# A change to a kernel

A Trainium2 kernel in raw Bass. Each change is traced through the code before it is run; then its result is given, and at the end why.

## The inputs

From the reference program:

~~~python
D_MODEL = 1024
BATCH = 1
SEQ = 256
DEPTH = 2
SSM_GROUP = 16
SSM_GROUPS = 32
SSM_WIDTH = SSM_GROUP * SSM_GROUPS
SSM_STATE = 64
N_HEADS = 8
HEAD_DIM = 64
V_DIM = 2 * HEAD_DIM
QK_WIDTH = N_HEADS * 2 * HEAD_DIM
ATTN_WIDTH = N_HEADS * V_DIM
Q_BLOCK = 128
ROPE_THETA = 10000.0
IN_COLS = SSM_WIDTH + 2 * QK_WIDTH + ATTN_WIDTH + 2 * D_MODEL
SPLITS = [SSM_WIDTH,
          SSM_WIDTH + QK_WIDTH,
          SSM_WIDTH + 2 * QK_WIDTH,
          SSM_WIDTH + 2 * QK_WIDTH + ATTN_WIDTH,
          SSM_WIDTH + 2 * QK_WIDTH + ATTN_WIDTH + D_MODEL]
D_FF = 2816
N_EXPERTS = 8
TOP_K = 2
N_DENSE = (DEPTH + 1) // 2
N_MOE = DEPTH // 2
EPS = 1e-6
SUBLN_EPS = 1e-5
kernel_name = 'hybrid_s5_diffattn_moe_trunk'
~~~

The reference program's inputs, by name, type and shape:

~~~text
x: float32 [1, 256, 1024]
positions: int32 [1, 256]
mix_norm: float32 [2, 1024]
w_in: float32 [2, 1024, 5632]
ssm_lambda_re: float32 [2, 32, 64]
ssm_lambda_im: float32 [2, 32, 64]
ssm_log_dt: float32 [2, 32]
ssm_b_re: float32 [2, 32, 64, 16]
ssm_b_im: float32 [2, 32, 64, 16]
ssm_c_re: float32 [2, 32, 16, 64]
ssm_c_im: float32 [2, 32, 16, 64]
ssm_d: float32 [2, 32, 16]
w_glu: float32 [2, 512, 512]
b_glu: float32 [2, 512]
lambda_q1: float32 [2, 64]
lambda_k1: float32 [2, 64]
lambda_q2: float32 [2, 64]
lambda_k2: float32 [2, 64]
subln: float32 [2, 128]
w_proj_ssm: float32 [2, 512, 1024]
w_proj_attn: float32 [2, 1024, 1024]
w_out: float32 [2, 1024, 1024]
ffn_norm: float32 [2, 1024]
dense_w_gate: float32 [1, 1024, 2816]
dense_w_up: float32 [1, 1024, 2816]
dense_w_down: float32 [1, 2816, 1024]
router_w: float32 [1, 1024, 8]
moe_w_gate: float32 [1, 8, 1024, 2816]
moe_w_up: float32 [1, 8, 1024, 2816]
moe_w_down: float32 [1, 8, 2816, 1024]
final_norm: float32 [1024]
~~~

## The kernel

This version passes the check below. Parts that the changes do not touch are left out, as marked.

~~~python
import math
from contextlib import ExitStack
import numpy as np
import concourse.bass as bass
from concourse import mybir
F32 = mybir.dt.float32
F32R = mybir.dt.float32r
BF16 = mybir.dt.bfloat16
I32 = mybir.dt.int32
U32 = mybir.dt.uint32
ALU = mybir.AluOpType
ACT = mybir.ActivationFunctionType
AX_X = mybir.AxisListType.X
P = 128
SEQ, D, DEPTH = 256, 1024, 2
NT = SEQ // P
KD = D // P
GROUPS, GCH, STATE = 32, 16, 64
PAIRS = GROUPS * STATE // P
SSM_W = GROUPS * GCH
CT = SSM_W // P
LAGS = 4
BLK = SEQ // LAGS
# ... lines 24 to 31 left out
PROLOGUE, FIRST = False, 0
NEG = -1.0e30
MAX_ROUNDS = EXPERTS + 3
# ... lines 35 to 39 left out
SEG = 33
# ... lines 41 to 56 left out
    if i < 20:
        return i // 2, i % 2, 2
    return LATE_SLOTS[i - 20]
BU_AT = {7: 0, 9: 1, 11: 2, 13: 3}
STATES_AT = {s + 1: b for s, b in BU_AT.items()}
Y_AT = {s + 2: b for s, b in BU_AT.items()}
GELU_AT = {s + 3: b for s, b in BU_AT.items()}
# ... lines 64 to 69 stand in the diff
def lam_init(l):
    return 0.8 - 0.6 * math.exp(-0.3 * l)
FFN_SLOTS = [("g", 0), ("u", 0)]
for _j in range(NJ - 1):
    FFN_SLOTS += [("g", _j + 1), ("u", _j + 1), ("d", _j)]
FFN_SLOTS += [("d", NJ - 1)]
FFN_AT = {what: i for i, what in enumerate(FFN_SLOTS)}
NB = 6
ROUND_SLOTS = [(w, 0, h) for w in "gu" for h in range(2)]
ROUND_SLOTS += [("g", 1, 0), ("g", 1, 1), ("u", 1, 0), ("u", 1, 1)]
for _j in range(2, NB - 1):
    ROUND_SLOTS += [("g", _j, 0), ("d", 2 * _j - 4, 0), ("g", _j, 1), ("d", 2 * _j - 3, 0), ("u", _j, 0), ("u", _j, 1)]
ROUND_SLOTS += [("gu", NB - 1, 0), ("gu", NB - 1, 1)] + [("d", _m, 0) for _m in range(2 * NB - 6, NJ)]
ROUND_AT = {what: i for i, what in enumerate(ROUND_SLOTS)}
# ... lines 84 to 90 stand in the diff
ROUND_USES = [ROUND_POS.count(p) for p in range(NR)]
COLUMN_ARRAYS = [
    ("b_glu", DEPTH * CT, lambda a: by_chunk(a["b_glu"][:, SSM_ORDER], CT)),
    ("ssm_d", DEPTH * PAIRS, lambda a: lag_rows(a["ssm_d"])),
    ("lam_re", DEPTH * PAIRS, lambda a: by_chunk(a["ssm_lambda_re"], PAIRS)),
    ("lam_im", DEPTH * PAIRS, lambda a: by_chunk(a["ssm_lambda_im"], PAIRS)),
    ("log_dt", DEPTH * PAIRS, lambda a: np.repeat(a["ssm_log_dt"].reshape(DEPTH, PAIRS, 2).transpose(2, 0, 1), STATE, 0)),
# ... lines 98 to 150 left out
def trunk(nc, t):
    ctx = ExitStack()
    with ctx:
        here = [(nc.sbuf_base + 63) // 64 * 64]
        def at(name, shape, dt, addr):
            return nc.alloc_sbuf_tensor_at(name, list(shape), dt, offset=addr)
# ... lines 157 to 169 left out
        def sem(name):
            return ctx.enter_context(nc.semaphore(name))
# ... lines 172 to 179 left out
        ident = sb("ident", [P, P])
# ... lines 181 to 191 left out
        dlag = column("ssm_d", DEPTH * PAIRS, l=DEPTH)
# ... lines 193 to 215 left out
        lamP = sb("lambda_powers", [P, 2, LAGS + 1, DEPTH * PAIRS])
        lamC = lamP[:, :, 1:LAGS + 1, :]
        gP = sb("zoh_powers", [P, 2, LAGS, DEPTH * PAIRS])
        w4 = sb("block_turn", [P, 2, DEPTH * PAIRS])
        m4 = sb("block_mag", [P, DEPTH * PAIRS])
        delta = sb("delta16", [P, GCH])
# ... lines 222 to 226 left out
        a_rr = room(16384)
        a_att = room(6144)
# ... lines 229 to 234 left out
        xn = at("x_normed", [P, NT, D], F32, a_v)
        uS = at("uT_by_lag", [P, LAGS, CT, BLK], F32, a_u)
        zT = at("zT_by_lag", [P, LAGS, CT, BLK], F32, a_u)
# ... lines 238 to 241 left out
        Ere = at("s5_c_re", [P, PAIRS, LAGS + 1, GCH], F32, a_tab + 16384)
        Ein = at("s5_c_nim", [P, PAIRS, LAGS + 1, GCH], F32, a_tab + 21504)
        Tm = at("s5_direct", [P, PAIRS, LAGS, GCH], F32, a_tab + 26624)
        Dd = at("s5_d_diag", [P, PAIRS, GCH], F32, a_tab + 30720)
# ... lines 246 to 249 left out
        RI = at("s5_r", [P, 2, 4 * BLK], F32, a_rr)
        AB = at("s5_products", [P, 2, 2, 4 * BLK], F32, a_rr + 4096)
        SS = at("s5_states", [P, 2, 2, 4 * BLK], F32, a_rr + 8192)
        dec = at("s5_decay", [P, PAIRS, BLK], F32, a_rr + 12288)
        pw1 = at("setup_tmp1", [P, PAIRS, LAGS, GCH], F32, a_rr)
        pw2 = at("setup_tmp2", [P, PAIRS, LAGS, GCH], F32, a_rr + 4096)
        TS = at("s5_direct_lags", [P, PAIRS, GCH], F32, a_rr + 8192)
        Bl = [at(f"s5_b_powers{l}", [P, 2, PAIRS, LAGS, GCH], F32, (a_q, a_k)[l]) for l in range(DEPTH)]
# ... lines 258 to 260 left out
        glt = at("glu_tanh", [P, CT, SEQ], F32, a_rr)
        ropeA = at("rope_a", [P, 512], F32, a_att)
        ropeB = at("rope_b", [P, 512], F32, a_att + 2048)
        ropeC = at("rope_c", [P, 512], F32, a_att + 4096)
        prob = at("prob", [P, 2, 384], F32, a_att)
        wT = at("attn_wT", [P, 384], F32, a_att + 3072)
        osq = sb("o_square_out", [P, 256])
        osb = at("o_tok", [P, 256], F32, a_att + 4608)
        Braw = at("s5_b_raw", [P, 2, PAIRS, GCH], F32, a_att + 2048)
# ... lines 270 to 280 left out
        whx = [at("w_hi_more0", [P, 1, SLOT], F32R, a_rr), at("w_hi_more1", [P, 1, SLOT], F32R, a_tab + 16384)]
        wlx = [at("w_lo_more0", [P, 1, SLOT], F32R, a_rr + 8192), at("w_lo_more1", [P, 1, SLOT], F32R, a_tab + 24576)]
# ... lines 283 to 285 left out
        S0 = at("select_first", [P, NT, P], F32, a_att)
        S = at("select", [P, NT, P], BF16, a_hT + 12288)
        hs_tok = at("round_rows", [P, D], F32, a_att + 2048)
        ST = at("selectT", [P, SEQ], F32R, a_att + 1024)
# ... lines 290 to 342 left out
        rowh = rt("row_place", [P, NT, NT], U32)
# ... lines 344 to 358 left out
        invf = cols[:, COL_AT["inv_freq"]:COL_AT["inv_freq"] + HD // 2]
        lamp = su("lambda_prod", [P, 2, DEPTH, HD])
        lams = su("lambda_sum", [P, 2, DEPTH])
        lame = su("lambda_exp", [P, 2, DEPTH])
        dtt = su("ssm_dt", [P, DEPTH, PAIRS])
        q1 = su("ssm_q1", [P, DEPTH, PAIRS])
        q2 = su("ssm_q2", [P, DEPTH, PAIRS])
        q3 = su("ssm_q3", [P, DEPTH, PAIRS])
        q4 = su("ssm_q4", [P, DEPTH, PAIRS])
        Craw = at("s5_c_raw", [P, 2, PAIRS, GCH], F32, a_att)
        assert here[0] <= nc.sbuf_usable_end, (here[0], nc.sbuf_usable_end)
        assert mp[0] <= a_tab + 8192 and sp_[0] <= a_k + 8192
        PS = ctx.enter_context(nc.psum_tensor("psum", [P, 8, 512], F32))
        def bank(b):
            return PS[:, b, :]
        s_raw = [sem(f"raw_landed{p}") for p in range(NR)]
        s_hi, s_lo, s_used = sem("w_hi_ready"), sem("w_lo_ready"), sem("w_used")
        s_x0, s_cols, s_c, s_b = sem("x_landed"), sem("columns_landed"), sem("c_landed"), sem("b_landed")
        s_lam = sem("lambda_rows_landed")
        s_gf, s_rw, s_out = sem("final_gain_landed"), sem("router_landed"), sem("out_stored")
        s_pool, s_dve, s_actc = sem("pool_step"), sem("dve_step"), sem("act_step")
# ... lines 380 to 385 stand in the diff
        s_gr, s_xf, s_ft = sem("gain_row_landed"), sem("x_summed"), sem("dense_down_written")
        s_tr, s_thi = sem("tr_written"), sem("tr_hi_taken")
        s_trf = [sem("tr_free_even"), sem("tr_free_odd")]
        s_acc, s_accA, s_accV = sem("acc_written"), sem("acc_taken_act"), sem("acc_taken_dve")
        s_rope = sem("roped")
        s_bu, s_buf, s_rot = sem("bu_written"), sem("bu_taken"), sem("turned_back")
# ... lines 392 to 410 left out
        s_hr, s_hs, s_hl = sem("row_places_ready"), sem("rows_spread"), sem("round_rows_landed")
# ... lines 412 to 424 left out
        def used(seg, i, r=None):
# ... lines 426 to 444 left out
        def nslot(seg, i, r=None):
            return seg * SEG + i if seg < 3 else r * SEG + (3 * SEG + i)
        def by_lag(a):
            return a[:, :, :, :].rearrange("p j c k -> p (c k) j")
        def by_block(a):
            return a[:, :, :].rearrange("p c (k j) -> p (c k) j", j=LAGS)
# ... lines 451 to 473 left out
        def landed(seg, i, r=None):
# ... lines 475 to 480 left out
        def act_split(act, seg, i, r=None, ahead=False):
# ... lines 482 to 499 left out
        def dve_split(dve, seg, i, r=None, ahead=False):
            dve.wait_ge(s_hi, nslot(seg, i + (SEG + 1 if ahead else 1), r))
            h, l_ = split_of(seg, i)
            nc.vector.tensor_tensor(l_, raw_of(seg, i), h.bitcast(F32), ALU.subtract).then_inc(s_lo, 1)
        def split_ahead(split, eng, seg, i):
            if i + AHEAD < SEG:
                split(eng, seg, i + AHEAD)
            elif seg < 2:
                split(eng, seg + 1, i + AHEAD - SEG)
# ... lines 509 to 516 left out
            def do(self, ins):
                ins.then_inc(self.s, 1)
                self.n += 1
            def settle(self):
                if self.r is None:
                    self.eng.wait_ge(self.s, self.n)
                else:
                    self.eng.wait_ge(self.s, self.r * self.per + self.n)
        y_rows = nc.dram_tensor("y_rows", (MAX_ROUNDS, P, D), F32, kind="Internal").ap()
        h_rows = nc.dram_tensor("h_rows", (MAX_ROUNDS, P, D), F32, kind="Internal").ap()
        block = ctx.enter_context(nc.Block())
        @block.sync
        def _(sp):
            stream = t["stream"]
            def load(seg, i, src, r=None, ahead=False):
                if seg < 3:
                    before = seg * SEG + before_in(RAW_POS, i)
                    if before >= 0:
                        sp.wait_ge(s_lo, before + 1)
                elif r is PROLOGUE:
                    sp.wait_ge(s_lo, 3 * SEG + before_in(RAW_POS, i) + 1)
                else:
                    sp.wait_ge(s_lo, nslot(3, before_in(ROUND_POS, i) + (SEG + 1 if ahead else 1), r))
                sp.dma_start(raw_of(seg, i), src).then_inc(landed(seg, i, 0)[0], 16)
            sp.dma_start(x[:, :, :], t["x"].rearrange("(t p) d -> p t d", p=P)).then_inc(s_x0, 16)
            def load_gain(n):
                sp.dma_start(grow[:, :], t["gain_rows"][n:n + 1, :].to_broadcast([P, D])).then_inc(s_gr, 16)
            def load_s5(l):
                sp.dma_start(Braw[:, :, :, :], t["s5_b"][l]).then_inc(s_b, 16)
                sp.dma_start(Craw[:, :, :, :], t["s5_c"][l]).then_inc(s_c, 16)
            def rows(g, q):
                return slice(64 * g + GCH * q, 64 * g + GCH * (q + 1))
            def quad(a, g, d, q):
                return a[rows(g, d), :, :].rearrange("c (t q) k -> c t q k", q=4)[:, :, q, :]
            def u_to_lags(l):
                sp.wait_ge(s_accA, ACCA_L * l + 2)
                for q in range(4):
                    for d in range(LAGS):
                        for g in range(2):
                            sp.dma_start(quad(U4, g, d, q), uS[rows(g, q), LAGS - 1 - d, :, :]).then_inc(s_u4, 16)
            def z_from_lags(l):
                sp.wait_ge(s_yv, QUADS * (l + 1))
                for q in range(4):
# ... lines 560 to 569 stand in the diff
            for seg in range(3):
                for i in range(SEG):
                    load(seg, i, stream[seg * SEG + i])
                    if (seg, i) == (0, 1):
                        load_s5(0)
                    if seg != 1 and i == 28:
                        sp.wait_ge(s_sc, HEADS * (seg // 2 + 1))
                        load_gain(seg + 1)
                    if (seg, i) == (1, 5):
                        sp.wait_ge(s_xn, 8)
# ... lines 580 to 587 stand in the diff
                        z_from_lags(seg // 2)
            def round_src(i, e):
                return stream[bass.ds(e * SEG + (3 * SEG + i), 1), :, :].rearrange("o p n -> (o p) n")
            for i in range(LOADED):
                if i == NRAW:
                    sp.wait_ge(s_m, 4)
                load(3, i, stream[3 * SEG + i], PROLOGUE)
            sp.wait_ge(s_rounds, 1)
            def load_rows(r):
                sp.wait_ge(s_hs, 16 * 2 * NT)
                sp.wait_ge(s_hsw, r * 2 + 2)
                rows_of = h_rows[r + 1] if r is FIRST else h_rows[bass.ds(r + 1, 1), :, :].rearrange("o p d -> (o p) d")
                sp.dma_start(hs_tok[:, :], rows_of).then_inc(s_hl, 16)
            for i in range(LOADED, SEG):
                load(3, i, stream[3 * SEG + i], FIRST)
                if i == ROWS_AT:
                    load_rows(FIRST)
            for i in range(LOADED):
                load(3, i, stream[4 * SEG + i], FIRST, ahead=True)
            sp.wait_ge(s_route, 1)
            rounds = sp.value_load(rI[0:1, 0:1], min_val=EXPERTS, max_val=MAX_ROUNDS)
            def load_round(r, ahead):
                e = sp.value_load(eI[0:1, bass.ds(r, 1)], min_val=0, max_val=EXPERTS - 1)
                for i in range(LOADED, SEG):
                    load(3, i, round_src(i, e), r)
                    if ahead and i == ROWS_AT:
                        load_rows(r)
                if ahead:
                    e = sp.value_load(eI[0:1, bass.ds(r + 1, 1)], min_val=0, max_val=EXPERTS - 1)
# ... lines 617 to 625 left out
        def start_turns(own, l, V=nc.vector):
# ... lines 627 to 631 left out
            own.do(V.tensor_copy(dec[:, :, :], m.to_broadcast([P, PAIRS, BLK])))
            own.settle()
            own.do(V.memset(dec[:, :, 0:1], 0.0))
        def double_turns(own, n, V=nc.vector, scratch=None):
# ... lines 636 to 640 left out
            wr, wi = (tab[:, c, :, n:n + 1].to_broadcast([P, PAIRS, k]) for c in range(2))
# ... lines 642 to 646 left out
            own.do(V.tensor_tensor(T[:, 0], T[:, 0], u, ALU.subtract))
# ... lines 648 to 650 left out
        def _(pool):
            own = Own(pool, s_pool)
            nc.gpsimd.memset(onerow[:, :], 1.0).then_inc(s_one, 1)
            own.do(nc.gpsimd.memset(ident[:, :], 0.0))
            own.do(nc.gpsimd.memset(maskb[:, :], 0.0))
            own.settle()
            own.do(nc.gpsimd.affine_select(out=ident[:, :], in_=ident[:, :], compare_op=ALU.not_equal, fill=1.0,
# ... lines 658 to 662 left out
            nc.gpsimd.tensor_copy(identb[:, :], ident[:, :]).then_inc(s_const, 1)
# ... lines 664 to 710 left out
            G_ = nc.gpsimd
            over_q = lambda a: a.rearrange("p (o e) -> p o e", o=1).to_broadcast([P, NT, 8])
            own.do(G_.tensor_scalar(beyond[:, :, :], placed[:, :, :], float(P), None, ALU.is_gt))
            own.do(G_.tensor_tensor(later[:, :], overc[:, :], iota8[:, :], ALU.subtract))
            own.settle()
            own.do(G_.tensor_scalar(later[:, :], later[:, :], float(EXPERTS - 1), None, ALU.add))
            own.settle()
            own.do(G_.tensor_tensor(at_round[:, :, :], beyond[:, :, :], over_q(later[:, :]), ALU.mult))
            own.do(G_.tensor_scalar(at_row[:, :, :], beyond[:, :, :], -float(P), -1.0, ALU.mult, ALU.add))
            own.settle()
            own.do(G_.tensor_tensor(at_round[:, :, :], at_round[:, :, :], over_q(iota8[:, :]), ALU.add))
            own.do(G_.tensor_tensor(at_row[:, :, :], at_row[:, :, :], placed[:, :, :], ALU.add))
            own.settle()
            own.do(G_.tensor_scalar(beyond[:, :, :], at_round[:, :, :], float(P), None, ALU.mult))
            own.settle()
            own.do(G_.tensor_tensor(at_row[:, :, :], at_row[:, :, :], beyond[:, :, :], ALU.add))
            for c in range(2):
                own.do(G_.tensor_tensor(mine[:, c, 0], over_q(iota8[:, :]), topf[:, :, c:c + 1].to_broadcast([P, NT, 8]), ALU.subtract))
            own.settle()
            for c in range(2):
                own.do(G_.tensor_scalar(mine[:, c, 0], mine[:, c, 0], 0.0, None, ALU.is_equal))
            own.settle()
            for c in range(2):
                own.do(G_.tensor_tensor(mine[:, c, 1], mine[:, c, 0], at_row[:, :, :], ALU.mult))
            own.settle()
            for c in range(2):
                own.do(G_.tensor_tensor(mine[:, c, 0], mine[:, c, 0], at_round[:, :, :], ALU.mult))
            own.settle()
            for n in (4, 2, 1):
                for c in range(2):
                    own.do(G_.tensor_tensor(mine[:, c, :, :, 0:n], mine[:, c, :, :, 0:n], mine[:, c, :, :, n:2 * n], ALU.add))
                own.settle()
# ... lines 743 to 752 stand in the diff
            for k in range(3):
                own.do(nc.gpsimd.tensor_tensor(ohr[:, k, :], ohr[:, k, :], over[:, :], ALU.mult))
            own.do(nc.gpsimd.memset(eF[:, 8:12], 0.0))
            own.do(nc.gpsimd.tensor_copy(eF[:, 0:8], iota8[:, :]))
            for q in range(NT):
                own.do(nc.gpsimd.tensor_scalar(placeR[:, q, 0:8], placed[:, q, :], -1.0, None, ALU.add))
                own.do(nc.gpsimd.tensor_copy(gateR[:, q, 0:8], G[:, q, :]))
            own.settle()
            for k in range(3):
                one = ohr[:, k, :].rearrange("p (o e) -> p o e", o=1).to_broadcast([P, 1 + 2 * NT, 8])
# ... lines 763 to 768 left out
            own.settle()
            own.do(nc.gpsimd.tensor_copy(eF[:, 8:11], picked[:, :, 0]))
            for q in range(NT):
                own.do(nc.gpsimd.tensor_copy(gateR[:, q, 8:11], picked[:, :, 1 + NT + q]))
            for q in range(NT):
                own.do(nc.gpsimd.tensor_scalar(placeR[:, q, 8:11], picked[:, :, 1 + q], -1.0 - P, None, ALU.add))
                own.do(nc.gpsimd.memset(placeR[:, q, 11:12], -1.0))
# ... lines 776 to 781 stand in the diff
            own.settle()
            for c, g_ in enumerate((g1, g2)):
                own.do(G_.tensor_tensor(rowf[:, c, :], rowd[:, :] if c == 0 else rowf[:, 1, :], in_last[:, c, :], ALU.mult))
                own.do(G_.tensor_tensor(wgt[:, c, :], g_[:, :], in_last[:, c, :], ALU.mult))
            own.settle()
            for c, g_ in enumerate((g1, g2)):
                own.do(G_.tensor_tensor(rowf[:, c, :], rowf[:, c, :], mine[:, c, 1, :, 0], ALU.add))
                own.do(G_.tensor_tensor(wgt[:, c, :], g_[:, :], wgt[:, c, :], ALU.subtract))
            own.settle()
            own.settle()
            G_.memset(rowd[:, :], 0.0).then_inc(s_idx, 1)
            pool.wait_ge(s_idx, 2)
            pool.wait_ge(s_hs, 16 * 2 * NT)
            for c in range(2):
                for q in range(NT):
                    if c:
                        pool.wait_ge(s_gadd, q + 1)
                    G_.indirect_dma_start(xn[:, q, :], None, y_rows.rearrange("r p d -> (r p) d"),
                                          bass.IndirectOffsetOnAxis(ap=rowi[:, c, q:q + 1], axis=0)).then_inc(s_g[q], 16)
            norm_power(4)
        @block.scalar
        def _(act):
# ... lines 804 to 806 left out
            act.dma_start(rows_[:, :], t["rows"].to_broadcast([P, 4 * DEPTH * HD])).then_inc(s_lam, 16)
# ... lines 808 to 834 left out
            def setup_taken(l, w, h):
# ... lines 836 to 840 left out
                else:
                    i = nc.scalar.activation(TS[:, :, :].rearrange("p q n -> p (q n)"), b[:, 0:PAIRS * GCH], ACT.Copy)
                i.then_inc(s_trf[n % 2], 1)
            act_split(act, 0, 0)
            for l in range(DEPTH):
# ... lines 846 to 854 left out
                for s in range(SEG):
                    if s == 3:
                        if l:
                            act.wait_ge(s_zt, 16 * 32)
                        for q in range(2):
                            act.wait_ge(s_acc, 2 * B0 + q + 1)
                            nc.scalar.activation(uS[:, :, 2 * q:2 * q + 2, :].rearrange("p i c k -> p i (c k)"),
                                                 bank(q).rearrange("p (n i) -> p i n", i=LAGS), ACT.Copy).then_inc(s_accA, 1)
# ... lines 863 to 903 left out
                    if s < SEG - 1:
                        split_ahead(act_split, act, seg, s)
# ... lines 906 to 957 left out
                if l == 1:
                    act.wait_ge(s_ss, 16)
                    act.dma_start(gfin[:, :], t["final_norm"].rearrange("(o d) -> o d", o=1).to_broadcast([P, D])).then_inc(s_gf, 16)
                if l == 0:
                    split_ahead(act_split, act, seg, SEG - 1)
                    for j in range(NJ):
                        if j < NJ - 1:
                            split_ahead(act_split, act, 1, FFN_AT["g", j + 1] - AHEAD)
                            split_ahead(act_split, act, 1, FFN_AT["u", j + 1] - AHEAD)
# ... lines 967 to 972 left out
                        split_ahead(act_split, act, 1, FFN_AT["d", j] - AHEAD)
                        for buf, n in FILLS[2 * j:2 * j + 2]:
                            act.dma_start((h_rows if buf == "h" else y_rows)[n, :, :].rearrange("p (k c) -> p k c", c=P),
                                          onerow.rearrange("p (o c) -> p o c", o=1).to_broadcast([P, KD, P])).then_inc(s_yz, 16)
# ... lines 977 to 981 left out
                    split_ahead(act_split, act, 1, SEG - 2)
# ... lines 983 to 1002 left out
            def act_round(r, first, last=False):
# ... lines 1004 to 1035 left out
                if not last:
                    act.wait_ge(s_ysh, r * 2 + 4)
                    act.dma_start(y_rows[bass.ds(r, 1), :, :].rearrange("o p d -> (o p) d"), yrow[:, :]).then_inc(s_yw, 16)
# ... lines 1039 to 1050 left out
        def _(dve):
            own = Own(dve, s_dve)
            V = nc.vector
            def times_gain(n, q, c, ready=None):
# ... lines 1055 to 1059 left out
                own.do(V.tensor_tensor(xn[:, q, cs], x[:, q, cs], grow[:, cs], ALU.mult))
            def row_scale(n, q):
                dve.wait_ge(s_rstd, NT * n + q + 1)
                own.settle()
                for c in range(2):
                    cs = slice(c * 512, (c + 1) * 512)
                    V.tensor_scalar(xn[:, q, cs], xn[:, q, cs], rstd[:, q:q + 1], None, ALU.mult).then_inc(s_xn, 1)
# ... lines 1067 to 1094 left out
            def lambdas():
# ... lines 1096 to 1099 left out
                V.tensor_reduce(lams[:, :, :], lamp[:, :, :, :], AX_X, ALU.add).then_inc(s_lams, 1)
            def constants():
                dve.wait_ge(s_lame, 1)
                dve.wait_ge(s_trig, 3)
                own.do(V.tensor_tensor(nlam[:, :], lame[:, 1], lame[:, 0], ALU.subtract))
# ... lines 1105 to 1129 left out
                own.do(V.tensor_tensor(f(q4), f(q2), f(lim), ALU.mult))
                own.do(V.tensor_tensor(f(s5fi), f(q2), f(lre), ALU.mult))
                own.do(V.tensor_tensor(f(q3), f(q1), f(lim), ALU.mult))
                own.settle()
                own.do(V.tensor_tensor(f(s5fr), f(s5fr), f(q4), ALU.add))
                own.do(V.tensor_tensor(f(s5fi), f(s5fi), f(q3), ALU.subtract))
# ... lines 1136 to 1141 stand in the diff
                    own.do(V.tensor_tensor(t2, a[1], b[1], ALU.mult))
                    own.do(V.tensor_tensor(t3, a[0], b[1], ALU.mult))
                    own.do(V.tensor_tensor(t4, a[1], b[0], ALU.mult))
                    own.settle()
                    own.do(V.tensor_tensor(o[0], t1, t2, ALU.subtract))
                    own.do(V.tensor_tensor(o[1], t3, t4, ALU.add))
                t1, t2, t3, t4 = (flat(a) for a in (q1, q2, q3, q4))
                lam = [(lr[:, d], li[:, d]) for d in range(LAGS + 1)]
# ... lines 1150 to 1155 stand in the diff
                cmul((w4[:, 0], w4[:, 1]), w2, w2, t1, t2, t3, t4)
                own.do(V.tensor_tensor(m4[:, :], flat(s5m), flat(s5m), ALU.mult))
                own.settle()
                V.tensor_tensor(m4[:, :], m4[:, :], m4[:, :], ALU.mult).then_inc(s_w4, 1)
                fr, fi = (flat(a).rearrange("p (o n) -> p o n", o=1).to_broadcast([P, LAGS, DEPTH * PAIRS])
                          for a in (s5fr, s5fi))
                tmp = [a[:, 8 * d:8 * d + 8].rearrange("p q d n -> p (q d n)")[:, 0:LAGS * DEPTH * PAIRS]
                       .rearrange("p (d n) -> p d n", d=LAGS) for d in range(2) for a in (pw1, pw2)]
                cmul((gP[:, 0], gP[:, 1]), (lr[:, 0:LAGS], li[:, 0:LAGS]), (fr, fi), *tmp)
                own.settle()
            def b_powers(l, part):
                if part == 0:
                    dve.wait_ge(s_b, 16 * (l + 1))
                ls = slice(l * PAIRS, (l + 1) * PAIRS)
                full = [P, PAIRS, LAGS, GCH]
                br, bi = (Braw[:, c].rearrange("p q (o n) -> p q o n", o=1).to_broadcast(full) for c in range(2))
                gr, gi = (gP[:, c, :, ls].rearrange("p d (q o) -> p q d o", o=1).to_broadcast(full) for c in range(2))
                x1, x2 = pw1[:, :, :, :], pw2[:, :, :, :]
                if part == 0:
                    own.do(V.tensor_tensor(x1, br, gr, ALU.mult))
                    own.do(V.tensor_tensor(x2, bi, gi, ALU.mult))
                    own.settle()
                    V.tensor_tensor(Bl[l][:, 0], x1, x2, ALU.subtract).then_inc(s_bl, 1)
                    dve.wait_ge(s_bl, 2 * l + 1)
                    return
                own.do(V.tensor_tensor(x1, br, gi, ALU.mult))
                own.do(V.tensor_tensor(x2, bi, gr, ALU.mult))
# ... lines 1183 to 1199 stand in the diff
                          for c in range(2))
                if part == 0:
                    own.do(V.tensor_tensor(x1, cr, pr, ALU.mult))
                    own.do(V.tensor_tensor(x2, ci, pi, ALU.mult))
                    own.settle()
                    own.do(V.tensor_tensor(Ere[:, :, 1:LAGS + 1, :], x1, x2, ALU.subtract))
                    own.settle()
                    return
# ... lines 1208 to 1216 stand in the diff
                i = V.scalar_tensor_tensor(dst, src, scale, hi.bitcast(F32), ALU.mult, ALU.subtract)
                if last:
                    i.then_inc(s_trf[n % 2], 1)
            def norm_lo(l, which, g):
                n = TR_AT[l, ("h1", "h2")[which], g]
                q, kh = g // 2, g % 2
                dve.wait_ge(s_thi, thi[0] + (g if which else H1_ORDER.index(g)) + 1)
                at_ = (slice(None), slice(4 * kh, 4 * kh + 4), slice(q * P, (q + 1) * P))
                V.tensor_tensor(hTl[at_], bank(norm_bank(l, which, g)).rearrange("p (k n) -> p k n", n=P), hTh[at_].bitcast(F32),
                                ALU.subtract).then_inc(s_trf[n % 2], 1)
            def rope(l, b, q):
# ... lines 1228 to 1236 left out
                bc3 = lambda a: a.rearrange("p (g f) -> p g f", g=1).to_broadcast([P, 8, 32])
# ... lines 1238 to 1248 left out
            def states(l, b):
# ... lines 1250 to 1253 left out
                turn = [tab[:, c, cs, :].rearrange("p (o q) k -> p o (q k)", o=1).to_broadcast([P, 2, 4 * BLK]) for c in range(2)]
# ... lines 1255 to 1261 left out
                own.do(V.tensor_tensor(RI[:, 1], A[:, 1], B[:, 0], ALU.subtract))
# ... lines 1263 to 1274 left out
                own.do(V.tensor_tensor(SS[:, b % 2, 0], A[:, 0], B[:, 1], ALU.subtract))
# ... lines 1276 to 1295 left out
            for q in range(NT):
                dve.wait_ge(s_rstd, q + 1)
                for c in range(2):
                    cs = slice(c * 512, (c + 1) * 512)
                    V.scalar_tensor_tensor(xn[:, q, cs], x[:, q, cs], rstd[:, q:q + 1], bank(6 + c),
                                           ALU.mult, ALU.mult).then_inc(s_xn, 1)
            dve_split(dve, 0, 0)
            for l in range(DEPTH):
# ... lines 1304 to 1308 left out
                if l == 0:
                    dve_split(dve, seg, 1)
                    lambdas()
                B0 = BLOCK_COUNT * l
                for s in range(SEG):
# ... lines 1314 to 1358 left out
                    if 0 <= s - 15 < HEADS:
                        h = s - 15
                        dve.wait_ge(s_sc, HEADS * l + h + 1)
                        own.do(V.tensor_reduce(mx[:, 0:2], PS[:, 2:4, 256:384], AX_X, ALU.max))
                        own.do(V.tensor_reduce(mx[:, 2:4], PS[:, 2:4, 0:256], AX_X, ALU.max))
# ... lines 1364 to 1367 left out
                        dve.wait_ge(s_ors, HEADS * l + h + 1)
                        for q in range(NT):
                            i = V.tensor_scalar(osb[:, q * P:(q + 1) * P], osb[:, q * P:(q + 1) * P], ors[:, q:q + 1],
                                                None, ALU.mult)
                        i.then_inc(s_on, 1)
                    if s == Z_LANDED_AT:
# ... lines 1374 to 1389 stand in the diff
                        rope(l, (s - 2) // 2, 0)
                    if s in (5, 7, 9, 11):
                        rope(l, (s - 3) // 2, 1)
                    if s == 23:
                        dve.wait_ge(s_ygh, 2 * (l + 1))
                        V.scalar_tensor_tensor(by_block(ySl), by_lag(zT), 0.25, by_block(ySh).bitcast(F32), ALU.mult,
                                               ALU.subtract).then_inc(s_ygl, 1)
# ... lines 1397 to 1402 left out
                                  hTh[:, 2 * g:2 * g + 2, :].rearrange("p k n -> p (k n)"), 0.5, n)
                    if s in (25, 26, 27, 29):
                        out_block(l, {25: PS0, 26: PS0 + 1, 27: PA0, 29: PA0 + 1}[s])
                    if s in (27, 29):
                        cs = slice(0, 512) if s == 27 else slice(512, 1024)
                        dve.wait_ge(s_accV, accv[0])
# ... lines 1409 to 1416 stand in the diff
                def summed(q, c):
                    out_block(l, WO0 + c, [q])
                    return s_accV, accv[0]
                n = 2 * l + 1
                if l:
                    dve_split(dve, 3, 0, PROLOGUE)
                    dve.wait_ge(s_rwh, 1)
                    V.tensor_tensor(rwl, rw[:, :, :], rwh.bitcast(F32), ALU.subtract).then_inc(s_rwl, 1)
# ... lines 1425 to 1440 left out
                if l == 0:
                    split_ahead(dve_split, dve, seg, SEG - 1)
                    for j in range(NJ):
                        if j < NJ - 1:
                            split_ahead(dve_split, dve, 1, FFN_AT["g", j + 1] - AHEAD)
                            split_ahead(dve_split, dve, 1, FFN_AT["u", j + 1] - AHEAD)
                        dve.wait_ge(s_sg, j + 1)
                        dve.wait_ge(s_gu, j + 1)
                        if j:
                            dve.wait_ge(s_alo, j)
                        V.tensor_tensor(act_t[:, :], sg[:, :], bank(gate_bank(j) + 1), ALU.mult).then_inc(s_act, 1)
# ... lines 1452 to 1457 stand in the diff
                            start_turns(own, 1)
                            own.settle()
                        if 4 <= j < 10:
                            turns(DOUBLINGS[j - 4:j - 3])
                        thi[0] += 1
                        dve.wait_ge(s_thi, thi[0])
                        V.tensor_tensor(aTl[:, j % 2].rearrange("p k n -> p (k n)"), act_t[:, :],
                                        aTh[:, j % 2].rearrange("p k n -> p (k n)").bitcast(F32),
                                        ALU.subtract).then_inc(s_alo, 1)
                    split_ahead(dve_split, dve, 1, SEG - 2)
# ... lines 1468 to 1483 left out
                    dve_split(dve, 2, 1)
# ... lines 1485 to 1511 left out
            V.tensor_tensor(ex2[:, :], top[:, :, 1], top[:, :, 0], ALU.subtract).then_inc(s_lg, 1)
            own.settle()
            dve.wait_ge(s_const, 2)
            spread = lambda a: a.rearrange("p (t o) -> p t o", o=1).to_broadcast([P, NT, 8])
            eights = iota8[:, :].rearrange("p (o e) -> p o e", o=1).to_broadcast([P, NT, 8])
            own.do(V.tensor_tensor(oh1[:, :, :], eights, topf[:, :, 0:1].to_broadcast([P, NT, 8]), ALU.is_equal))
            own.do(V.tensor_tensor(oh2[:, :, :], eights, topf[:, :, 1:2].to_broadcast([P, NT, 8]), ALU.is_equal))
# ... lines 1519 to 1550 left out
            def hs_lo(g):
                V.tensor_tensor(hsl[:, 4 * g:4 * g + 4, :].rearrange("p k n -> p (k n)"), bank(2 + g),
                                hsh[:, 4 * g:4 * g + 4, :].rearrange("p k n -> p (k n)").bitcast(F32),
                                ALU.subtract).then_inc(s_hsf, 1)
            dve_split(dve, 3, 1, PROLOGUE)
# ... lines 1556 to 1558 left out
            dve_split(dve, 3, 2, PROLOGUE)
# ... lines 1560 to 1568 left out
            def add_rows(c):
                for q in range(NT):
# ... lines 1571 to 1573 left out
                    V.scalar_tensor_tensor(x[:, q, :], xn[:, q, :], wgt[:, c, q:q + 1], x[:, q, :], ALU.mult, ALU.add).then_inc(s_gadd, 1)
            THI0 = thi[0]
            def dve_round(r, first, last=False):
# ... lines 1577 to 1582 left out
                def act_lo(j):
                    t, n = hi_taken(f"act{j}"), block_width(j)
                    V.tensor_tensor(bTl[:, j % 2, 0:n // P].rearrange("p k n -> p (k n)"), bank(4 + t % 2)[:, 0:n],
                                    bTh[:, j % 2, 0:n // P].rearrange("p k n -> p (k n)").bitcast(F32),
                                    ALU.subtract).then_inc(s_trf[t % 2], 1)
                for i in range(SEG):
# ... lines 1589 to 1604 left out
                    if not last or i + RAHEAD < SEG:
                        round_split(dve_split, dve, i, r)
                    if last and i == 4:
                        own.do(V.tensor_copy(gcol[:, :], gateR[:, :, bass.ds(r, 1)].rearrange("p t o -> p (t o)")))
                    if i in (7, 13, 19, 25):
                        act_lo((i - 7) // 6)
                    if last and i == SEG // 2:
                        own.do(V.tensor_copy(pcol[:, :], placeR[:, :, bass.ds(r, 1)].rearrange("p t o -> p (t o)")))
# ... lines 1613 to 1621 left out
                for c in range(2 if last else 0):
                    dve.wait_ge(s_ysh, r * 2 + (2 + c + 1))
                    V.tensor_tensor(ysl[:, c * 512:(c + 1) * 512], bank(c), ysh[:, c * 512:(c + 1) * 512].bitcast(F32),
                                    ALU.subtract).then_inc(s_ysl, 1)
# ... lines 1626 to 1642 left out
        def _(pe):
# ... lines 1644 to 1656 left out
            def transposes(dst, srcs):
                for k, s in enumerate(srcs):
                    i = nc.tensor.transpose(dst[:, k * P:(k + 1) * P], s, ident[:, :])
# ... lines 1660 to 1663 left out
            def to_T(l, name, n, groups=range(4)):
                for g in groups:
                    q, kh = g // 2, g % 2
                    b = tr_bank(TR_AT[l, name, g]) if n else bank(norm_bank(0, 0, g))
                    pe.wait_ge(s_xn, 4 * n + (g + 1 if n or g % 2 == 0 else 4))
                    transposes(b, [xn[:, q, k * P:(k + 1) * P] for k in range(4 * kh, 4 * kh + 4)])
            def setup(l, w, h):
# ... lines 1671 to 1677 stand in the diff
                        for r in halves:
                            i = mm(b[r, k * STATE:(k + 1) * STATE],
                                   Bl[l][r, h // 2, 8 * (h % 2) + k, :, :].rearrange("p d n -> p (d n)"), ident[r, r],
                                   start=(k == 0), stop=(k == 7))
                else:
                    for p in range(PAIRS):
                        for c, E in enumerate((Ere, Ein)):
                            for r in halves:
                                mm(b[r, p * GCH:(p + 1) * GCH], Bl[l][r, c, p, :, :].rearrange("p d n -> p (d n)"), E[r, p, 0, :],
                                   start=(p == 0 and c == 0), stop=False)
                    for r in halves:
                        i = mm(b[r, 0:PAIRS * GCH], ident[r, r], Dd[r, :, :].rearrange("p q n -> p (q n)"), start=False, stop=True)
                i.then_inc(s_tr, 1)
            def between(l, todo):
                for what, h in todo:
# ... lines 1693 to 1749 left out
                    elif what == "y":
# ... lines 1751 to 1756 left out
                        for k in range(4):
                            p = 4 * h + k
                            S = SS[:, h % 2, :, k * BLK:(k + 1) * BLK]
                            for g in range(2):
# ... lines 1761 to 1763 left out
                                mm(o[:, 1:BLK], Ere[r, p, 1:LAGS + 1, :].rearrange("p d n -> p (d n)"), S[r, 0, 0:BLK - 1], start=False, stop=False)
                                i = mm(o[:, 1:BLK], Ein[r, p, 1:LAGS + 1, :].rearrange("p d n -> p (d n)"), S[r, 1, 0:BLK - 1], start=False, stop=(k == 3))
# ... lines 1766 to 1781 left out
            for l in range(DEPTH):
# ... lines 1783 to 1789 left out
                for s in range(SEG - 2):
# ... lines 1791 to 1811 left out
                    pe.wait_ge(s_lo, nslot(seg, s) + 1)
# ... lines 1813 to 1856 left out
                for q in range(NT):
                    for s in (SEG - 2, SEG - 1):
# ... lines 1859 to 1861 left out
                        pe.wait_ge(s_lo, nslot(seg, s) + 1)
# ... lines 1863 to 1878 left out
                if l == 0:
                    def gate_up2(j):
                        for n, what in enumerate("gu"):
# ... lines 1882 to 1884 left out
                            pe.wait_ge(s_lo, nslot(1, i_) + 1)
# ... lines 1886 to 1896 left out
                    for j in range(NJ):
# ... lines 1898 to 1903 left out
                        pe.wait_ge(s_lo, nslot(1, i_) + 1)
# ... lines 1905 to 1930 left out
            for q in range(NT):
                i = nc.tensor.transpose(b[:, q * 16:(q + 1) * 16], lgT[0:2 * EXPERTS, q * P:(q + 1) * P],
                                        ident[0:2 * EXPERTS, 0:2 * EXPERTS])
# ... lines 1934 to 1942 left out
            def turn_rows(g):
                for k in range(4):
                    i = nc.tensor.transpose(bank(2 + g)[:, k * P:(k + 1) * P], hs_tok[:, (4 * g + k) * P:(4 * g + k + 1) * P], ident[:, :])
# ... lines 1946 to 1948 left out
            for g in range(2):
                for kk in range(4):
                    k = 4 * g + kk
                    for q in range(NT):
                        i = mm(bank(2 + g)[:, kk * P:(kk + 1) * P], xn[:, q, k * P:(k + 1) * P], S0[:, q, :],
# ... lines 1954 to 1974 left out
            def pe_round(r, last=False):
                def up(i):
# ... lines 1977 to 1987 left out
                    pe.wait_ge(s_lo, nslot(3, i, r) + 1)
# ... lines 1989 to 1998 left out
                def down(i):
# ... lines 2000 to 2003 left out
                    pe.wait_ge(s_lo, nslot(3, i, r) + 1)
# ... lines 2005 to 2044 left out
SSM_ORDER = np.arange(SSM_W).reshape(CT, 4, 2, GCH).transpose(0, 2, 1, 3).reshape(-1)
def lag_rows(d):
    rows = np.zeros((2, LAGS, GCH, DEPTH, PAIRS), d.dtype)
    rows[:, 0] = d.reshape(DEPTH, PAIRS, 2, GCH).transpose(2, 3, 0, 1)
# ... lines 2049 to 2085 left out
INPUTS = {
# ... lines 2087 to 2090 left out
    "s5_b": lambda a: np.stack([a[n].reshape(DEPTH, PAIRS, 2, STATE, GCH).transpose(0, 2, 3, 1, 4)
                                .reshape(DEPTH, P, PAIRS, GCH) for n in ("ssm_b_re", "ssm_b_im")], 2),
    "s5_c": lambda a: np.stack([a[n].reshape(DEPTH, PAIRS, 2, GCH, STATE).transpose(0, 2, 4, 1, 3)
                                .reshape(DEPTH, P, PAIRS, GCH) for n in ("ssm_c_re", "ssm_c_im")], 2),
# ... lines 2095 to 2113 left out
~~~

## The check

Each version is built for the chip and then run in the instruction-level simulator with its race detector on. The run must end, and the outputs must be finite and agree with the reference within bounds. A version can fail by a data race, a semaphore race, a deadlock, NaN or inf, wrong values, a read of memory that it has not written, or a refusal by the build. The simulator fills memory that was never written with NaN and refuses most reads of bytes that still belong to an earlier tile.

## Change 1, to the kernel above

~~~diff
--- before.py
+++ after.py
@@ -64,6 +64,7 @@
 Z_LANDED_AT = 19
 SETUP_MID = {5: [("bT", 2), ("bT", 3)]}
 SETUP_TAIL = {4: [("bT", 0), ("bT", 1)], 5: [("tT", 0)]}
+SHIFT_AT = {26: (0, 1), 27: (2,), 28: (3,)}
 FFN_SETUP = {4: ([("bT", 0), ("bT", 1)], [("bT", 2), ("bT", 3)]), 6: ([("tT", 0)], [])}
 def block_column(b):
     return (b - PS0 if b < PA0 else b - PA0 if b < WO0 else b - WO0) * 512
@@ -84,7 +85,8 @@
 LAST_UP = [ROUND_AT["u" if j < NB - 1 else "gu", j, 1] for j in range(NB)]
 SCATTERS = [(0, 0, 6), (1, 0, 7), (0, 1, 0), (1, 1, 1)]
 NR, RAHEAD = 5, 3
-ROWS_AT = 24
+ROWS_AT = 28
+SPREAD_AT = (8, 12, 16)
 FILLS = [("h", n) for n in range(1, MAX_ROUNDS)] + [("y", n) for n in range(EXPERTS - 1, MAX_ROUNDS)]
 LOADED = NR + RAHEAD
 ROUND_POS = [i % 5 if i < 25 else (i - 25) % 4 for i in range(SEG)]
@@ -380,6 +382,7 @@
         s_const = sem("constants_ready")
         s_q1, s_lams, s_lame = sem("decay_angle_ready"), sem("lambda_sums_ready"), sem("lambda_exp_ready")
         s_ang, s_trig, s_dt = sem("angles_ready"), sem("trig_ready"), sem("dt_ready")
+        s_e0 = sem("c_first_lag_ready")
         s_bl, s_e, s_tmz, s_tm = sem("b_powers_ready"), sem("c_powers_ready"), sem("direct_zeroed"), sem("direct_landed")
         s_u4, s_zt = sem("u_lags_landed"), sem("z_landed")
         s_of, s_ss, s_rstd, s_xn = sem("out_times_gain"), sem("norm_sum"), sem("norm_rstd_ready"), sem("x_normed_ready")
@@ -560,10 +563,10 @@
                     for j in range(LAGS):
                         for g in range(2):
                             sp.dma_start(zT[rows(g, q), j, :, :], quad(U4, g, j, q)).then_inc(s_zt, 16)
-            def shift_direct(l):
+            def shift_direct(l, lags):
                 sp.wait_ge(s_tmz, l + 1)
                 sp.wait_ge(*freed(TR_AT[l, "tT", 0]))
-                for d in range(LAGS):
+                for d in lags:
                     for e in range(d + 1):
                         for g in range(2):
                             sp.dma_start(Tm[rows(g, d), :, LAGS - 1 - d + e, :], TS[rows(g, e), :, :]).then_inc(s_tm, 16)
@@ -580,8 +583,10 @@
                         load_gain(2)
                     if (seg, i) == (1, 4):
                         load_s5(1)
-                    if (seg, i) in ((0, 11), (1, 26)):
-                        shift_direct(seg)
+                    if (seg, i) == (0, 11):
+                        shift_direct(0, range(LAGS))
+                    if seg == 1 and i in SHIFT_AT:
+                        shift_direct(1, SHIFT_AT[i])
                     if seg != 1 and i == 8:
                         u_to_lags(seg // 2)
                     if seg != 1 and i == 21:
@@ -743,10 +748,12 @@
             G_.tensor_copy(rowh[:, :, :], mine[:, :, 1, :, 0]).then_inc(s_hr, 1)
             pool.wait_ge(s_hr, 1)
             pool.wait_ge(s_yz, 16 * (2 * MAX_ROUNDS - EXPERTS))
-            for c in range(2):
-                for q in range(NT):
-                    G_.indirect_dma_start(h_rows.rearrange("r p d -> (r p) d"), bass.IndirectOffsetOnAxis(ap=rowh[:, c, q:q + 1], axis=0),
-                                          xn[:, q, :], None).then_inc(s_hs, 16)
+            def spread_rows(c, q):
+                if c or q:
+                    pool.wait_ge(s_lo, nslot(3, SPREAD_AT[2 * c + q - 1], FIRST) + 1)
+                G_.indirect_dma_start(h_rows.rearrange("r p d -> (r p) d"), bass.IndirectOffsetOnAxis(ap=rowh[:, c, q:q + 1], axis=0),
+                                      xn[:, q, :], None).then_inc(s_hs, 16)
+            spread_rows(0, 0)
             for k in range(3):
                 own.do(nc.gpsimd.tensor_scalar(ohr[:, k, :], overc[:, :], float(k + 1), None, ALU.is_equal))
             own.settle()
@@ -776,6 +783,9 @@
                 own.do(nc.gpsimd.memset(gateR[:, q, 11:12], 0.0))
             own.settle()
             nc.gpsimd.tensor_copy(eI[:, :], eF[:, :]).then_inc(s_route, 1)
+            spread_rows(0, 1)
+            spread_rows(1, 0)
+            spread_rows(1, 1)
             for c, g_ in enumerate((g1, g2)):
                 own.do(G_.tensor_scalar(in_last[:, c, :], mine[:, c, 0, :, 0], rF[:, 1:2], None, ALU.is_equal))
                 own.do(G_.tensor_tensor(rowd[:, :] if c == 0 else rowf[:, 1, :], mine[:, 1 - c, 1, :, 0], mine[:, c, 1, :, 0], ALU.subtract))
@@ -1136,6 +1146,7 @@
                 own.settle()
                 own.do(V.tensor_tensor(f(s5fr), f(s5fr), f(dtt), ALU.mult))
                 own.do(V.tensor_tensor(f(s5fi), f(s5fi), f(dtt), ALU.mult))
+                dve_split(dve, 0, 2)
                 def cmul(o, a, b, t1, t2, t3, t4):
                     own.settle()
                     own.do(V.tensor_tensor(t1, a[0], b[0], ALU.mult))
@@ -1150,6 +1161,7 @@
                 cmul(lam[2], lam[1], lam[1], t1, t2, t3, t4)
                 cmul(lam[3], lam[2], lam[1], t1, t2, t3, t4)
                 cmul(lam[4], lam[2], lam[2], t1, t2, t3, t4)
+                dve_split(dve, 0, 3)
                 w2 = (flat(dtt), angk[:, 0:DEPTH * PAIRS])
                 c1 = (flat(s5c), flat(s5s))
                 cmul(w2, c1, c1, t1, t2, t3, t4)
@@ -1183,17 +1195,18 @@
                 own.settle()
                 V.tensor_tensor(Bl[l][:, 1], x1, x2, ALU.add).then_inc(s_bl, 1)
                 dve.wait_ge(s_bl, 2 * l + 2)
+            def c_first(l):
+                dve.wait_ge(s_c, 16 * (l + 1))
+                if l == 0:
+                    own.do(V.tensor_reduce(delta[:, :], ident[:, :].rearrange("p (r c) -> p c r", c=GCH), AX_X, ALU.add))
+                own.do(V.tensor_copy(Ere[:, :, 0, :], Craw[:, 0]))
+                own.do(V.tensor_scalar(Ein[:, :, 0, :], Craw[:, 1], -1.0, None, ALU.mult))
+                own.settle()
+                V.tensor_tensor(Dd[:, :, :], dlag[:, l, :].rearrange("p (q o) -> p q o", o=1).to_broadcast([P, PAIRS, GCH]),
+                                delta[:, :].rearrange("p (o n) -> p o n", o=1).to_broadcast([P, PAIRS, GCH]), ALU.mult).then_inc(s_e0, 1)
+                dve.wait_ge(s_e0, l + 1)
             def c_powers(l, part):
                 ls = slice(l * PAIRS, (l + 1) * PAIRS)
-                if part == 0:
-                    dve.wait_ge(s_c, 16 * (l + 1))
-                    if l == 0:
-                        own.do(V.tensor_reduce(delta[:, :], ident[:, :].rearrange("p (r c) -> p c r", c=GCH), AX_X, ALU.add))
-                    own.do(V.tensor_copy(Ere[:, :, 0, :], Craw[:, 0]))
-                    own.do(V.tensor_scalar(Ein[:, :, 0, :], Craw[:, 1], -1.0, None, ALU.mult))
-                    own.settle()
-                    own.do(V.tensor_tensor(Dd[:, :, :], dlag[:, l, :].rearrange("p (q o) -> p q o", o=1).to_broadcast([P, PAIRS, GCH]),
-                                           delta[:, :].rearrange("p (o n) -> p o n", o=1).to_broadcast([P, PAIRS, GCH]), ALU.mult))
                 x1, x2 = pw1[:, :, :, :], pw2[:, :, :, :]
                 cr, ci = (Craw[:, c].rearrange("p q (o n) -> p q o n", o=1).to_broadcast([P, PAIRS, LAGS, GCH]) for c in range(2))
                 pr, pi = (lamC[:, c, :, ls].rearrange("p d (q o) -> p q d o", o=1).to_broadcast([P, PAIRS, LAGS, GCH])
@@ -1208,9 +1221,7 @@
                 own.do(V.tensor_tensor(x1, cr, pi, ALU.mult))
                 own.do(V.tensor_tensor(x2, ci, pr, ALU.mult))
                 own.settle()
-                own.do(V.tensor_tensor(x1, x1, x2, ALU.add))
-                own.settle()
-                V.tensor_scalar(Ein[:, :, 1:LAGS + 1, :], x1, -1.0, None, ALU.mult).then_inc(s_e, 1)
+                V.scalar_tensor_tensor(Ein[:, :, 1:LAGS + 1, :], x2, -1.0, x1, ALU.mult, ALU.subtract).then_inc(s_e, 1)
                 dve.wait_ge(s_e, l + 1)
             thi = [0]
             def lo_of(dst, src, hi, scale, n, last=True):
@@ -1374,16 +1385,15 @@
                         dve.wait_ge(s_ygh, 2 * l + 1)
                         V.scalar_tensor_tensor(by_block(ySl), by_lag(zT), 0.5, by_block(ySh).bitcast(F32),
                                                ALU.mult, ALU.subtract).then_inc(s_ygl, 1)
-                    if l == 0 and s < 5:
-                        split_ahead(dve_split, dve, seg, s)
                     if l == 0 and s == 0:
                         constants()
-                    if l == 0 and s == 1:
+                        dve_split(dve, 0, 4)
                         b_powers(0, 0)
-                    if l == 0 and s == 2:
+                        dve_split(dve, 0, 5)
                         b_powers(0, 1)
-                    if l == 0 and s in (2, 3):
-                        c_powers(0, s - 2)
+                        dve_split(dve, 0, 6)
+                        c_first(0)
+                        dve_split(dve, 0, 7)
                     if s in STATES_AT:
                         states(l, STATES_AT[s])
                     if s in (4, 6, 8, 10):
@@ -1409,8 +1419,13 @@
                         for q in range(NT):
                             i = V.tensor_tensor(gs[:, q, cs], gs[:, q, cs], ga[:, q, cs], ALU.add)
                         i.then_inc(s_m, 1)
-                    if s < SEG - 1 and (l or s >= 5):
+                    if l == 0 and s == 5:
+                        dve_split(dve, 0, 8)
+                        c_powers(0, 0)
+                    if s < SEG - 1 and (l or s >= 7):
                         split_ahead(dve_split, dve, seg, s)
+                    if l == 0 and s == 7:
+                        c_powers(0, 1)
                     if s == 21:
                         dve.wait_ge(s_accA, ACCA_L * l + 2 * sum(1 for k in range(GLU + 1) if k in EVAC_BY_ACT))
                         V.scalar_tensor_tensor(by_lag(zT), by_block(glt), 1.0, by_lag(zT), ALU.add, ALU.mult).then_inc(s_yg, 1)
@@ -1452,6 +1467,8 @@
                         split_ahead(dve_split, dve, 1, FFN_AT["d", j] - AHEAD)
                         if j in (1, 2):
                             b_powers(1, j - 1)
+                        if j == 3:
+                            c_first(1)
                         if j in (3, 4):
                             c_powers(1, j - 3)
                         if j == 4:
@@ -1671,7 +1688,7 @@
                 b = tr_bank(TR_AT[l, w, h])
                 pe.wait_ge(s_bl, 2 * l + (h // 2 + 1 if w == "bT" else 2))
                 if w == "tT":
-                    pe.wait_ge(s_e, l + 1)
+                    pe.wait_ge(s_e0, l + 1)
                 halves = [slice(64 * g, 64 * g + 64) for g in range(2)]
                 if w == "bT":
                     for k in range(8):
~~~

### Trace

1. The diff, hunk by hunk.
- `SHIFT_AT` is new; layer 1's `shift_direct` is split over SP slots 26, 27 and 28 (`Tm`, `TS`, `s_tm`).
- `ROWS_AT` goes from 24 to 28, and `SPREAD_AT = (8, 12, 16)` is new.
- `s_e0` is new.
- `shift_direct` takes `lags`, and its two call sites change.
- Pool: four indirect stores become `spread_rows`, one at the old place and three after `s_route`, each of the three waiting on `s_lo`.
- `constants` gains `dve_split(0, 2)` and `dve_split(0, 3)`.
- `c_first` is cut out of `c_powers` part 0. It writes `Ere` and `Ein` lag 0 and `Dd`, and raises `s_e0`.
- `Ein` lags 1..4 become one `scalar_tensor_tensor`.
- DVE slot loop, layer 0: `b_powers` and `c_first` move to s=0, `c_powers(0, 0)` to s=5, `c_powers(0, 1)` to s=7, with explicit splits 4 to 8.
- Layer 1: `c_first(1)` runs at j=3.
- PE: the "tT" setup waits `s_e0` in place of `s_e`.

2. Split order on DVE. Does each slot still get one split, in order? Layer 0 does 0 and 1 before the loop. The old loop then called `split_ahead` from s=0, so a gapless sequence gives AHEAD = 2. The new order is 2 and 3 (constants), 4, 5, 6, 7 (s=0), 8 (s=5), and from s=7 `split_ahead` gives 9. Nothing is doubled or missed, so the `s_lo` counts still name the same slots.

3. Can the early splits at s=0 deadlock? Split 7 waits for ScalarE's split 7, which ScalarE issues at its s=5, after its s=3 copies of `uS`. Those need `s_acc` for block 0 (slots 1 and 2). Setup work sits around slots 4 and 5 (`SETUP_TAIL`, `SETUP_MID`). "bT" 0 and 1 need `s_bl` 1, raised behind split 4; "bT" 2 and 3 need 2, behind split 5; "tT" needs `s_e0`, behind split 6. Each of these comes before split 7 on DVE. PE blocks 0 to 2 (slots 0 to 5) have their evacuation of block 0 on ScalarE. Split 8 follows `rope` at s=4 and s=5, which drains block 1. No cycle appears in the printed lines; the bodies of `act_split` and `used` are left out.

4. Pool stores. `spread_rows(0, 1)` waits `nslot(3, 8, FIRST) + 1` = 0*33 + 99 + 8 + 1 = 108; the last waits 116. `s_route` is now raised before the last three stores. SP's `load_rows(FIRST)` at i=28 waits `s_hs` 64, and by then SP has issued loads 0..28 of that segment, so slot 16 can be split. The source rows `xn` are overwritten only by the gather, behind `pool.wait_ge(s_hs, 16 * 2 * NT)`. This closes.

5. `shift_direct` for layer 1: lags (0, 1), (2,), (3,) together are the four of `range(LAGS)`. The number of DMAs is (1+2+3+4)*2 = 20 as before, so the `s_tm` total is unchanged. Each call repeats both waits.

6. The `Ein` formula: x2 * -1 - x1 = -(x1 + x2), equal to the old pair. Both inputs are settled by `own.settle()` above it. The three names are all [P, 16, 4, 16] in SBUF.

7. PE's wait moves from `s_e` to `s_e0`. What does "tT" read? `E[r, p, 0, :]`, `Dd` and `Bl`, with `ident` beside them. `c_first` settles `Ere`/`Ein` lag 0 before the `Dd` instruction that raises `s_e0`, so those reads are covered. Stage "y" reads `Ere[r, p, 1:LAGS + 1, :]`, which `s_e` used to cover through "tT". It also reads `SS`, made by `states`, first at s=8 (`STATES_AT`), after `c_powers(0, 1)` at s=7 and its `dve.wait_ge(s_e, l + 1)`. PE's own wait for the states is left out, but it must follow that write to use `SS`, which orders the lags too.

8. Scratch at `a_rr`: `pw1` holds bytes 0..4095 and `pw2` 4096..8191. `TS` starts at 8192, so the late `c_powers` does not touch it. `RI` and `AB` are first written by `states` at s=8, after s=7. Clear.

9. Inputs of the moved `c_powers`: `cr, ci` are `Craw[:, c]`. `Craw` is at `a_att`, 2*16*16*4 = 2048 bytes, so `a_att` + 0..2047. What else lives there? `ropeA = at("rope_a", [P, 512], F32, a_att)` takes 512*4 = 2048 bytes: exactly the same range. `ropeB` lies on `Braw` in the same way.

10. When does `rope` run in layer 0? `if s in (4, 6, 8, 10)` calls `rope(l, (s - 2) // 2, 0)`, and `if s in (5, 7, 9, 11)` the q=1 half. Previously `c_powers(0, 0)` and `(0, 1)` ran at s=2 and s=3, before the first `rope` at s=4. Now the DVE order is: s=0 `c_first` (reads intact `Craw`), s=4 `rope(0, 1, 0)`, s=5 `rope(0, 1, 1)`, then `c_powers(0, 0)`, s=6 `rope(0, 2, 0)`, s=7 `rope(0, 2, 1)`, then `c_powers(0, 1)`. In the loop text, the rope lines stand above the new `if l == 0 and s == 5` block.

11. Does anything refill `Craw` in between? `load_s5(0)` is issued at (0, 1) only, and `c_first` has already waited its `s_c` 16. `load_s5(1)` comes at (1, 4). So nothing restores it. The body of `rope` is partly left out, but `ropeA` is a name for rotary scratch over this range, and rotating a 512-column block needs such products. The printed lines name no other purpose for it.

12. Would it be reported as a race? The DMA that wrote `Craw` is waited on by DVE (`s_c`) before `rope`. The overwrite and the later read are both on DVE, with settles and waits between them. The bytes hold finite rotary products, not NaN, and the addresses are fixed rather than pool tiles. So the result is a clean read of wrong numbers.

13. Effect: `Ere` and `Ein` lags 1..4 of layer 0 become rotary products times lambda powers. "y" multiplies them into the carried states for every column from the second block on (`o[:, 1:BLK]`), so the SSM output of layer 0 is wrong almost everywhere. Layer 1 computes its powers at j=3 and 4 of the FFN, with no `rope` between, and is sound.

14. Weighing: splits, spreads, shifts and the `s_e0` handover close. The one fault is the late `c_powers(0, ·)` reading `Craw` after `ropeA` took its bytes. It is certain on any schedule, as both are in DVE program order. The run should end with finite, wrong outputs. The remaining doubt is the unprinted `rope` body.

Verdict before the run: it gives wrong values (chance of passing: 7 in 100).

### Result

The version read memory that it had not written, or went out of bounds.

~~~text
RuntimeError: Attempt to read data for sbuf tensor s5_c_raw_216 (id: 173) accessed memory that's potentially conflicting with
  - rope_a_123 (line 158, 
~~~

## Trying a fix

Steps 9 to 11 found it: `s5_c_raw_216` is `Craw`, `rope_a_123` is `ropeA`, to which line 158 belongs before the message is cut. Step 12 wrongly expected a clean read. Both late `c_powers` calls must precede `rope` at s=4; slots 2 and 3 need no new memory.

~~~diff
--- before.py
+++ after.py
@@ -1395,4 +1395,6 @@
                         c_first(0)
                         dve_split(dve, 0, 7)
+                    if l == 0 and s in (2, 3):
+                        c_powers(0, s - 2)
                     if s in STATES_AT:
                         states(l, STATES_AT[s])
@@ -1422,9 +1424,6 @@
                     if l == 0 and s == 5:
                         dve_split(dve, 0, 8)
-                        c_powers(0, 0)
                     if s < SEG - 1 and (l or s >= 7):
                         split_ahead(dve_split, dve, seg, s)
-                    if l == 0 and s == 7:
-                        c_powers(0, 1)
                     if s == 21:
                         dve.wait_ge(s_accA, ACCA_L * l + 2 * sum(1 for k in range(GLU + 1) if k in EVAC_BY_ACT))
~~~

Both reads of `Craw` now precede the first `rope`, in the slots where the passing kernel had them. Splits 2 to 9 keep their order, and `c_powers` waits only on DVE's own work. PE may read lag 0 of `Ere` and `Ein` while DVE writes lags 1 to 4, but the bytes differ. The remaining risk is a second fault in the later row stores or the split `shift_direct`, which the stopped run could have hidden. Chance of passing: 83 in 100.

The patched version passed the check.

The pass confirms that the `Craw` reads no longer meet `ropeA`'s bytes; the patched version was not run on a chip. The patch cures the fault and gives up the placement of `c_powers` at s=5 and s=7. "must precede `rope` at s=4" holds only while `Craw` shares bytes with the rotary scratch. The split row stores and `shift_direct` passed with the rest, but no run tested them alone.

## Why change 1 failed

The rule comes from the message and the stated check: most reads of bytes last written under another tensor's name are refused, even at fixed addresses. The refused read is likely the first product in `c_powers(0, 0)`. The lines of `rope` that write `ropeA` are left out; that they write it is inferred from its name, from the message and from the pass once the reads went back before `rope`.

Before the change, `c_powers` ran at s=2 and s=3, and that program order, with the settles behind its products, protected its reads of `Craw`.

A chip would be harmed: by the code's own order, VectorE would multiply rotary scratch in place of C, giving wrong powers (not run).

The trace in hindsight. Steps 9 to 11 found the overlap and the order, and their byte counts hold. Step 12 went wrong: "the addresses are fixed rather than pool tiles. So the result is a clean read of wrong numbers." It assumed, without testing, that only pool tiles are tracked for ownership. The stated check "refuses most reads of bytes that still belong to an earlier tile", and the printed kernel gives each overlay its own name through `nc.alloc_sbuf_tensor_at`. Step 14 then carried the error into the forecast: "The run should end with finite, wrong outputs." The check stops at the read instead, before any output is compared. The patched version keeps the splits, row stores, `shift_direct` calls and `s_e0` handover that step 14 cleared, and it passed.

To carry over. When a change moves a read later in a kernel with overlaid `alloc_sbuf_tensor_at` names, list every name on those bytes and what is written between the old place and the new. Most reads under the old name after a write under another, with no new write under the old name in between, are refused by this simulator before any output is compared. A reload in between, such as `load_s5(1)` for layer 1, makes the read sound if the engine that issues it is ordered after the other name's accesses to those bytes and the reader waits for it.
